# A change to a kernel

A Trainium2 kernel in raw Bass. Each change is traced through the code before it is run; then its result is given, and at the end why.

## The inputs

From the reference program:

~~~python
D_MODEL = 1024
BATCH = 1
SEQ = 1024
DEPTH = 1
MIX_WIDTH = D_MODEL
POOL_WIDTH = MIX_WIDTH // 2
SGU_WIDTH = MIX_WIDTH - POOL_WIDTH
POOL_WINDOWS = (2, 4, 8, 16)
POOL_GROUPS = len(POOL_WINDOWS)
POOL_GROUP_DIM = POOL_WIDTH // POOL_GROUPS
SGU_CHUNK = 128
SGU_HEADS = 4
SGU_HEAD_DIM = SGU_WIDTH // SGU_HEADS
IN_PROJ_WIDTH = POOL_WIDTH + 2 * SGU_WIDTH
PEER_HEADS = 8
PEER_N_KEYS = 128
PEER_N_EXPERTS = PEER_N_KEYS * PEER_N_KEYS
PEER_D_KEY = 256
PEER_HALF = PEER_D_KEY // 2
PEER_TOPK = 16
PEER_TOKEN_BLOCK = 128
N_MOD = 6
EPS = 1e-6
kernel_name = "hybrid_pool_sgu_peer_adaln"
_drawn_inputs = setup_inputs
def setup_inputs(seed: int = 0) -> dict:
    key = jax.random.key(seed)
    ks = jax.random.split(key, 20)
    f = jnp.float32
    D = D_MODEL
    L = DEPTH
    nrm = lambda k, shape, s: jax.random.normal(k, shape, f) * s
    return {
        "x": nrm(ks[0], (BATCH, SEQ, D), 1.0),
        "c": nrm(ks[1], (BATCH, D), 1.0),
        "w_ada": nrm(ks[2], (L, D, N_MOD * D), 0.5 * D ** -0.5),
        "b_ada": nrm(ks[3], (L, N_MOD * D), 0.02),
        "g_norm1": 1.0 + nrm(ks[4], (L, D), 0.05),
        "w_in": nrm(ks[5], (L, D, IN_PROJ_WIDTH), D ** -0.5),
        "w_pool": nrm(ks[6], (L, POOL_GROUPS, POOL_GROUP_DIM, POOL_GROUP_DIM), POOL_GROUP_DIM ** -0.5),
        "pool_scale": 1.0 + nrm(ks[7], (L, POOL_WIDTH), 0.1),
        "sgu_ln_g": 1.0 + nrm(ks[8], (L, SGU_WIDTH), 0.05),
        "sgu_ln_b": nrm(ks[9], (L, SGU_WIDTH), 0.02),
        "w_spatial": nrm(ks[10], (L, SGU_HEADS, SGU_CHUNK, SGU_CHUNK), SGU_CHUNK ** -0.5),
        "b_spatial": 1.0 + nrm(ks[11], (L, SGU_HEADS, SGU_CHUNK), 0.05),
        "w_out": nrm(ks[12], (L, MIX_WIDTH, D), MIX_WIDTH ** -0.5),
        "g_norm2": 1.0 + nrm(ks[13], (L, D), 0.05),
        "w_query": nrm(ks[14], (L, D, PEER_HEADS * PEER_D_KEY), D ** -0.5),
        "sub_keys": nrm(ks[15], (L, PEER_HEADS, 2, PEER_N_KEYS, PEER_HALF), PEER_HALF ** -0.5),
        "expert_down": nrm(ks[16], (L, PEER_N_EXPERTS, D), D ** -0.5),
        "expert_up": nrm(ks[17], (L, PEER_N_EXPERTS, D), PEER_HEADS ** -0.5),
        "g_final": 1.0 + nrm(ks[18], (D,), 0.05),
    }
def setup_inputs(seed=0):
    import zlib
    import numpy as np
    out = dict(_drawn_inputs(seed))
    spreads = {}
    factors = {'g_norm1': 2.98,
     'pool_scale': 2.839,
     'sgu_ln_g': 6.421,
     'sgu_ln_b': 27.971,
     'b_spatial': 4.462,
     'g_norm2': 14.271}
    for name, (base, spread) in spreads.items():
        noise = np.random.default_rng([zlib.crc32(name.encode()), seed]).standard_normal(out[name].shape)
        drawn = base * np.exp(spread * noise) if base else spread * noise
        out[name] = __import__('jax').numpy.asarray(drawn.astype(out[name].dtype))
    for name, factor in factors.items():
        out[name] = (out[name] * factor).astype(out[name].dtype)
    return out
~~~

## The kernel

This version passes the check below. Parts that the changes do not touch are left out, as marked.

~~~python
from contextlib import ExitStack
import numpy as np
import concourse.bass as bass
from concourse import mybir
F32 = mybir.dt.float32
U32 = mybir.dt.uint32
ALU = mybir.AluOpType
ACT = mybir.ActivationFunctionType
AX_X = mybir.AxisListType.X
P = 128
D = 1024
SEQ = 1024
TILES = SEQ // P
KC = D // P
HALF = 512
QUADS = 4
QROWS = P // QUADS
QCOLS = D // QUADS
POOL_WINDOWS = (2, 4, 8, 16)
GROUPS = len(POOL_WINDOWS)
HALO = max(POOL_WINDOWS)
IN_WIDTH = 3 * HALF
N_MOD = 6
SHIFT1, SCALE1, GATE1, SHIFT2, SCALE2, GATE2 = range(N_MOD)
HEADS = 8
SIDES = 2 * HEADS
KEYS = 128
TOPK = 16
SLOTS = HEADS * TOPK
EPS = 1e-6
LOWEST = -3.0e38
PAIR = 2
PAIRS = HEADS // PAIR
TURNS = TILES * PAIRS
TURN = PAIR * TOPK
GATHERS = TURN // QUADS
SIDE = KC * P + KEYS
RING_MIX = 7
RING = 9
RING_WORK = 6
MIX_TILES = 2
LATE_SLOT = 268
LATE_ORDER = (4, 5, 7, 8, 6, 0, 1, 2, 3)
ADA_STAGE = (0, 1, 0, 1, 0, 0)
ADA_FILL = (1, 1, 2, 2, 3, 4)
ROOT1, FACTOR1, SCALE_H, TURN_H, COPY_H = 0, 1, 2, 3, 4
PROJECT_V, NORM_V, ROOT_V, SCALE_V = 5, 9, 10, 12
PROJECT_A, PROJECT_U, SPATIAL, COPY_A, COPY_U = 9, 13, 14, 13, 21
WINDOWS, MEANS, GATED, POOLED, COPY_Y, PROJECT_OUT, RESIDUAL = 21, 22, 23, 24, 25, 25, 34
MIX_STEPS = RESIDUAL + 1
MIX_HEAD = PROJECT_A
MIX_AT = {1: -MIX_HEAD, 2: 31, 3: 70, 4: 109, 5: 150, 6: 190, 7: 230}
SCALE_W_SLOTS = (3, 6, 9, 12)
STATS2, ROOT2, NORM2, TURN_H2, COPY_H2 = 0, 1, 2, 3, 4
PREP_AT = [45, 36, 28] + [24] * (TILES - 3)
SCALE_SLOT, ADD_SLOT, SQUARE_SLOT, PAIR_SUM_SLOT, ROOT_SLOT, NORM_SLOT = 0, 3, 5, 7, 9, 11
END_LATER = [0, 10] + [0] * (TILES - 2)
SPLIT_SLOT = SLOTS * TILES - PAIR * PAIR * GATHERS
SPLIT_SCALE, SPLIT_ADD, SPLIT_SQUARE, SPLIT_PAIR, SPLIT_ROOT, SPLIT_NORM = 1, 3, 5, 7, 9, 11
ENDS = [(t, 0, QUADS) for t in range(TILES - 1)] + [(TILES - 1, 0, 2), (TILES - 1, 2, QUADS)]
KEPT_FROM = 3
TO_END_SLOT = 80
ROWS_STEP, SUM_STEP, GATE_STEP, SPREAD_STEP = 14, 15, 17, 18
ROUTE_STEPS = 19
EXP_SLOT, MOVE_SLOT = 11, 19
SIDES_BEFORE = (20, 15, 10, 5)
SIDES_CLOSE = (17, 13, 9, 5)
ROUTE_AT = [None, 2, 28, 50, 74, 98]
for _t in range(1, TILES):
    ROUTE_AT += [SLOTS * _t + s for s in (2, 28, 68, 94)][:2 if _t == TILES - 1 else 4]
HELD_FROM = 11
ROUTE_AT[HELD_FROM] = 289
ROUTINGS = [(0, (0,)), (0, (1,))] + [(e, tuple(range(PAIR))) for e in range(1, TURNS)]
HEAD_GATHERS = TOPK // QUADS
BATCHES = [((0, 1), (2,), (3,), (4,))]
BATCHES += [((PAIRS * t + 1, PAIRS * t + 2), (PAIRS * t + 3, PAIRS * t + 4)) for t in range(1, TILES)]
def head_range(heads, each):
    return slice(heads[0] * each, (heads[-1] + 1) * each)
C_IDENT = 0
C_QUADS = C_IDENT + P
C_IOTA = C_QUADS + P
C_OWN = C_IOTA + TOPK
C_EPS = C_OWN + QUADS
C_ALL = C_EPS + 1
def shape_constants():
    out = np.zeros((P, C_ALL), np.float32)
    s, t = np.arange(P)[:, None], np.arange(P)[None, :]
    out[:, C_IDENT:C_IDENT + P] = np.eye(P)
    out[:, C_QUADS:C_QUADS + P] = s % QROWS == t % QROWS
    out[:, C_IOTA:C_IOTA + TOPK] = np.arange(TOPK)
    out[:, C_OWN:C_OWN + QUADS] = s // QROWS == np.arange(QUADS)
    out[:, C_EPS] = EPS
    return out
def first_tile_constants():
    s, t = np.arange(P)[:, None], np.arange(P)[None, :]
    factors = [np.broadcast_to(1.0 / np.minimum(t + 1.0, w), (P, P)) for w in POOL_WINDOWS]
    return np.concatenate(factors + [s <= t], axis=1).astype(np.float32)
class Slot:
    def __init__(self, g, routing, group, column, segment):
        self.g, self.routing, self.group, self.column, self.segment = g, routing, group, column, segment
        self.tile, self.s = g // SLOTS, g % SLOTS
        self.ring = g % RING_MIX if g < LATE_SLOT else LATE_ORDER[g % RING]
        self.fill, self.before = 0, None
        self.first = self.last = self.opens = False
def slot_table():
    table, starts = [], []
    for t in range(TILES):
        for n, routings in enumerate(BATCHES[t]):
            for group in range(QUADS):
                starts.append((len(table), t, group))
                of_group = [(r, ROUTINGS[r][0] % PAIRS, i) for r in routings
                            for i in range(GATHERS)[head_range(ROUTINGS[r][1], HEAD_GATHERS)]]
                for m, (r, q, i) in enumerate(of_group):
                    x = Slot(len(table), r, group, (group * PAIRS + q) * GATHERS + i, len(starts) - 1)
                    x.first = n == 0 and group % 2 == 0 and m == 0
                    x.last = n == len(BATCHES[t]) - 1 and m == len(of_group) - 1
                    x.opens = group == 0 and (m == 0 or of_group[m - 1][0] != r)
                    table.append(x)
    fills, last = [0] * RING, [None] * RING
    for x in table:
        fills[x.ring] += 1
        x.fill, x.before = fills[x.ring], last[x.ring]
        last[x.ring] = x.g
    return table, starts
TABLE, SEGMENTS = slot_table()
FIRST_SIDES = {2: 4, 3: 5}
SIDE_BUFS = 3
SIDE_AT = {(ROUTE_AT[e] - (SIDES_CLOSE if e == HELD_FROM else SIDES_BEFORE)[b]): (e, b)
           for e in range(2, TURNS) for b in range(4)}
assert len(SIDE_AT) == 4 * (TURNS - 2)
def streamed(e):
    return e < HELD_FROM
def side_order():
    order, load_of, held_now, count = {}, {}, [], 0
    for e in range(TURNS):
        q = e % PAIRS if e // PAIRS % 2 == 0 else PAIRS - 1 - e % PAIRS
        own = [4 * q + b for b in range(4)]
        if streamed(e):
            there = [side for side, _ in held_now if side in own]
            own = there + [side for side in own if side not in there]
        for b, side in enumerate(own):
            order[e, b] = side
            if not streamed(e) or (e == 0 and b >= 2):
                continue
            if side not in dict(held_now):
# ... lines 146 to 149 left out
SIDE_OF, LOAD_OF = side_order()
FIRST_USE, LAST_USE = {}, {}
# ... lines 152 to 154 left out
def wide_bank_uses():
# ... lines 156 to 159 left out
    for t in range(1, TILES):
        uses += [(SLOTS * (t - 1) + PREP_AT[t - 1] + TURN_H2 + 2 * half, ("turn", t, half)) for half in range(2)]
        uses += [(SLOTS * t + PAIR_SUM_SLOT + END_LATER[t], ("pair", t - 1))]
    uses += [(SPLIT_SLOT + SPLIT_PAIR, ("pair", TILES - 1)), (SLOTS * TILES, ("pair", TILES))]
    taken = {g + i for g, _ in uses for i in range(2)}
    for e in range(1, TURNS):
        g = ROUTE_AT[e] + MOVE_SLOT
        while g in taken or g + 1 in taken:
            g += 1
        taken |= {g, g + 1}
# ... lines 170 to 172 left out
WIDE_USE, WIDE_AT = wide_bank_uses()
def build(nc, x, w_ada, b_ada, columns, w_in, w_pool, pool_scale, w_spatial_t, b_spatial, w_out, g_norm2,
          sides, experts, g_final, constants, first_constants, x1_dram, out):
    with ExitStack() as ctx:
        def sb(name, shape, dt=F32):
            return ctx.enter_context(nc.sbuf_tensor(name, shape, dt))
        def sem(name):
            return ctx.enter_context(nc.semaphore(name))
# ... lines 181 to 186 left out
        ada_stage = [work[:, i * KC * D:(i + 1) * KC * D].rearrange("p (k n) -> p k n", k=KC) for i in range(2)]
        ring = [work[:, r * 2 * D:(r + 1) * 2 * D] for r in range(RING_WORK)] + [more_ring[:, :]]
        at_sides = RING_WORK * 2 * D
        ring += [weights[:, SIDES * SIDE:SIDES * SIDE + 2 * D], work[:, at_sides:at_sides + 2 * D]]
        side_buf = [work[:, at_sides + i * SIDE:at_sides + (i + 1) * SIDE] for i in range(2)]
        at_spread = at_sides + 2 * SIDE
# ... lines 193 to 212 left out
        end = HALO + P
# ... lines 214 to 219 left out
        a_t = sb("a_t", [P, GROUPS, end])
        diag = sb("diag", [P, RING, QROWS])
        diag_flat = diag[:, :, :].rearrange("p r t -> p (r t)")
        ones, tril_t = diag_flat[:, 0:P], diag_flat[:, P:2 * P]
        wide = sb("wide", [P, 3 * HALF])
        score = wide[:, 0:HALF].rearrange("p (b k) -> p b k", b=4)
        cand = wide[:, HALF:2 * HALF].rearrange("p (h k) -> p h k", h=PAIR)
        cand2 = wide[:, 2 * HALF:3 * HALF].rearrange("p (h k) -> p h k", h=PAIR)
        score2 = wide[:, 2 * HALF:3 * HALF].rearrange("p (b k) -> p b k", b=4)
        first_factors = wide[:, 2 * HALF:3 * HALF].rearrange("p (g t) -> p g t", g=GROUPS)
# ... lines 230 to 233 left out
        top_f = sb("top_f", [P, 4, TOPK])
        sel_f = sb("sel_f", [P, 2, PAIR, TOPK])
        found = sb("found", [P, 2, PAIR, TOPK])
        best = sb("best", [P, PAIR, TOPK])
        logits = sb("logits", [P, TURN])
        expd = sb("expd", [P, TURN])
        chosen = sb("chosen", [P, 2, TURN])
        chosen_own = sb("chosen_own", [P, QUADS, 2 * TURN])
        gate = sb("gate", [P, QUADS, PAIRS * GATHERS])
        gate_flat = gate[:, :, :].rearrange("p g i -> p (g i)")
        act_in = sb("act_in", [P, TURN])
        act_out = sb("act_out", [P, TURN])
        weight = sb("weight", [P, TURN])
        top_i = sb("top_i", [P, 4, TOPK], U32)
        sel = sb("sel", [P, PAIR, TOPK], U32)
        sel_ab = sb("sel_ab", [P, 2, PAIR, TOPK], U32)
        expert_rows = sb("expert_rows", [P, QUADS, PAIRS * GATHERS], U32)
        rows_flat = expert_rows[:, :, :].rearrange("p g i -> p (g i)")
        const = sb("const", [P, C_ALL])
# ... lines 253 to 267 left out
        c_act = sb("c_act", [P, KC])
        stat = sb("stat", [P, 24])
        v_stats = sb("v_stats", [P, 6])
        v_mean_var = sb("v_mean_var", [P, 2])
        h2_stats = sb("h2_stats", [P, 2, 6])
        h2_mean_var = sb("h2_mean_var", [P, 2])
        sums = sb("sums", [P, 2, PAIR])
        ps_sum = ctx.enter_context(nc.psum_tensor("ps_sum", [P, QUADS, QCOLS], F32))
        ps_mod = ps_sum[:, :, :].rearrange("p g n -> p (g n)")
        ps_small = ctx.enter_context(nc.psum_tensor("ps_small", [P, HALF], F32))
        ps_s = ps_small[:, P:2 * P]
        ps_mod1 = ps_small[:, 0:2 * KC]
        ps_wide = ctx.enter_context(nc.psum_tensor("ps_wide", [P, HALF], F32))
        ps_m01 = ctx.enter_context(nc.psum_tensor("ps_m01", [P, D], F32))
        ps_m2 = ctx.enter_context(nc.psum_tensor("ps_m2", [P, HALF], F32))
        ps_m3 = ctx.enter_context(nc.psum_tensor("ps_m3", [P, HALF], F32))
        ps_v, ps_a, ps_u, ps_sgu, ps_y = ps_m2, ps_m3, ps_m01[:, 0:HALF], ps_m01[:, HALF:D], ps_m2
        ps_out = [ps_m01[:, 0:HALF], ps_m3[:, :]]
        ps_x1 = ps_m01[:, :].rearrange("p (g n) -> p g n", g=QUADS)
        ps_moved, ps_pair = ps_wide[:, 0:2 * TURN], ps_wide[:, 0:QUADS]
        s_cols = sem("columns_loaded")
        s_const = sem("const_loaded")
        s_first = sem("first_constants_loaded")
        s_b_ada = sem("b_ada_rows_loaded")
        s_gate2_b = sem("gate2_bias_loaded")
        s_ada_w = [sem(f"ada_stage{i // 2}_half{i % 2}_loaded") for i in range(4)]
        s_w_in = [sem(f"w_in_{n}_loaded") for n in "vau"]
        s_w_out = [sem(f"w_out{n}_loaded") for n in range(2)]
        s_small = sem("small_weights_loaded")
        s_g2 = sem("g_norm2_loaded")
        s_gf = sem("g_final_loaded")
        s_x = sem("x_loaded")
        s_x1n = sem("x1_next_loaded")
        s_x1f = sem("x1_final_loaded")
        s_x1k = [sem(f"x1_kept{i}_loaded") for i in range(2)]
        s_x1q = sem("x1_brought_to_end")
        s_x1_st = sem("x1_stored")
        s_out = sem("out_stored")
        s_side = [sem(f"side_buffer{i}_loaded") for i in range(SIDE_BUFS)]
        s_side0 = sem("first_sides_in_ring_loaded")
# ... lines 308 to 363 left out
        s_row = [sem(f"expert_row{r}_landed") for r in range(RING)]
        s_free = sem("ring_slots_used")
        s_dots = sem("dots_ready")
        s_gelu = sem("gelu_ready")
        s_weight = sem("weights_ready")
        s_diag = sem("diags_ready")
        s_scaled = sem("sums_scaled")
        s_added = sem("residual_added")
        s_ssq3 = sem("final_squares_ready")
        s_rms3 = sem("final_factor_ready")
        s_final = sem("y_ready")
        s_spare = sem("spare_root_taken")
        x_v = x.rearrange("b (t p) d -> (b t) p d", p=P)
        out_v = out.rearrange("b (t g k) (c n) -> (b t) c k g n", g=QUADS, k=QROWS, c=QUADS)
        x1_rows = x1_dram.rearrange("t (g k) (c n) -> t c k g n", g=QUADS, c=QUADS)
        block = ctx.enter_context(nc.Block())
        def quarter(c):
            return slice(c * QROWS, (c + 1) * QROWS)
        def mixer_steps(g):
            return [(t, g - at) for t, at in MIX_AT.items() if 0 <= g - at < MIX_STEPS]
        def side_weights(e, b):
            if (e, b) in LOAD_OF:
                buf = side_buf[LOAD_OF[e, b] % SIDE_BUFS]
            else:
                buf = held[SIDE_OF[e, b]] if e else ring[FIRST_SIDES[b]]
            return buf[:, 0:KC * P].rearrange("p (k n) -> p k n", k=KC), buf[:, KC * P:SIDE]
        def ps_query(n):
            return (ps_m2, ps_m3)[n % 2][:, 0:P] if n < 4 else ps_small[:, 0:P]
        @block.sync
        def _(sp):
            sp.dma_start(cols[:, :], columns).then_inc(s_cols, 16)
            def load_ada(m, half):
                if m == GATE1:
                    sp.wait_ge(s_acc, 4 * half + 4)
                elif m > GATE1:
                    sp.wait_ge(s_acc, (m - 2 if m < GATE2 else SCALE2) * KC + 4 * half + 4)
                part = ada_stage[ADA_STAGE[m]][:, 4 * half:4 * half + 4, :]
                sp.dma_start(part, w_ada[m, half]).then_inc(s_ada_w[2 * ADA_STAGE[m] + half], 16)
            def load_x(t):
                if t:
                    sp.wait_ge(s_x1, t)
                sp.dma_start(x_buf[:, :], x_v[t]).then_inc(s_x, 16)
            def store_x1(t):
                sp.wait_ge(s_x1, t + 1)
                sp.dma_start(x1_dram[t], h_buf[:, :]).then_inc(s_x1_st, 16)
            def load_side(e, b):
                n = LOAD_OF[e, b]
                if n >= SIDE_BUFS:
                    before = LAST_USE[n - SIDE_BUFS]
                    sp.wait_ge(s_score, 4 * before[0] + before[1] + 1)
                sp.dma_start(side_buf[n % SIDE_BUFS], sides[SIDE_OF[e, b]]).then_inc(s_side[n % SIDE_BUFS], 16)
            def load_x1_next(t):
                sp.wait_ge(s_x1_st, 16 * (t + 1))
                if t >= KEPT_FROM:
                    if t < KEPT_FROM + 2:
                        sp.wait_ge(s_x1, TILES)
                    else:
                        sp.wait_ge(s_x1q, t - KEPT_FROM - 1)
                    sp.dma_start(x1_kept[t][:, :], x1_dram[t]).then_inc(s_x1k[t % 2], 16)
                    return
                if t >= 2:
                    sp.wait_ge(s_out, 64 * (t - 1))
                else:
                    sp.wait_ge(s_scaled_w, len(SCALE_W_SLOTS))
                    sp.wait_ge(s_x1_gated, 1)
                sp.dma_start(h2_next[:, :], x1_dram[t]).then_inc(s_x1n, 16)
            def load_x1_final(t):
                if t == 0:
                    sp.wait_ge(s_pooled, 5)
                elif t == 1:
                    sp.wait_ge(s_pooled, TILES)
                else:
                    sp.wait_ge(s_added, t)
                for c in range(QUADS):
                    sp.dma_start(x1_fin[quarter(c), :, :], x1_rows[t, c]).then_inc(s_x1f, 16)
            def store_out(n):
                t, first, end = ENDS[n]
                sp.wait_ge(s_final, n + 1)
                for c in range(QUADS):
                    sp.dma_start(out_v[t, c][:, first:end, :], y[quarter(c), first:end, :]).then_inc(s_out, 16)
            sp.dma_start(const[:, :], constants).then_inc(s_const, 16)
            load_x(0)
# ... lines 446 to 460 left out
            for m in (GATE1, SHIFT2, SCALE2):
                sp.dma_start(totals[m][0:1, :], b_ada[m * D:(m + 1) * D].unsqueeze(0)).then_inc(s_b_ada, 16)
            load_ada(GATE1, 0)
            load_ada(GATE1, 1)
# ... lines 465 to 471 left out
            for c in range(QUADS):
                at = GATE2 * D + c * QCOLS
                sp.dma_start(gate2[quarter(c), :], b_ada[at:at + QCOLS].partition_broadcast(QROWS)).then_inc(s_gate2_b, 16)
                sp.dma_start(gf[quarter(c), :],
                             g_final[c * QCOLS:(c + 1) * QCOLS].partition_broadcast(QROWS)).then_inc(s_gf, 16)
            sp.wait_ge(s_acc, (SHIFT2 + 1) * KC)
            for b in range(2):
                load_side(0, b)
            for b in range(2, 4):
                sp.dma_start(ring[FIRST_SIDES[b]][:, 0:SIDE], sides[b]).then_inc(s_side0, 16)
            load_x(1)
            store_x1(0)
            load_ada(GATE2, 0)
            load_ada(GATE2, 1)
            for n in range(2, 6 + SIDE_BUFS):
                load_side(*FIRST_USE[n])
            for g in range(TILES * SLOTS):
                t, s = g // SLOTS, g % SLOTS
                for tile, at in MIX_AT.items():
                    if g == at + RESIDUAL and tile < TILES - 1:
# ... lines 492 to 497 left out
                            for n in range(4 * q, 4 * q + 4):
                                sp.dma_start(held[n], sides[n]).then_inc(s_held[q == PAIRS - 1], 16)
                    if tile == 4 and g == at + MEANS + 1:
                        load_x1_final(0)
                    if tile == TILES - 1 and g == at + POOLED + 1:
                        load_x1_final(1)
                if g - 4 in SIDE_AT and SIDE_AT[g - 4] in LOAD_OF:
                    n = LOAD_OF[SIDE_AT[g - 4]]
                    if LAST_USE[n] == SIDE_AT[g - 4] and n + SIDE_BUFS in FIRST_USE:
                        load_side(*FIRST_USE[n + SIDE_BUFS])
                if t and s == ADD_SLOT + 1 and MIX_TILES <= t < KEPT_FROM:
                    load_x1_final(t)
                if t and s == NORM_SLOT + END_LATER[t] + 1:
                    store_out(t - 1)
                if t + 1 < TILES - 1 and s == PREP_AT[t] - 8:
                    load_x1_next(t + 1)
                if g == SPLIT_SLOT + SPLIT_NORM + 1:
                    store_out(TILES - 1)
            store_out(TILES)
            sp.wait_ge(s_out, 64 * (TILES + 1))
        @block.gpsimd
        def _(pool):
            nc.gpsimd.memset(a_t[:, :, 0:HALO], 0.0).then_inc(s_halo0, 1)
            for row in (gate1, shift2, scale2):
                nc.gpsimd.memset(row[:, :], 0.0).then_inc(s_zero, 1)
            pool.wait_ge(s_acc, N_MOD * KC)
            for x in TABLE:
                if x.opens:
                    pool.wait_ge(s_placed, x.routing + 1)
                if x.g == LATE_SLOT:
                    pool.wait_ge(s_o, TILES)
                if x.before is not None:
                    pool.wait_ge(s_free, x.before + 1)
                elif x.ring == RING - 1:
                    pool.wait_ge(s_score, 4 * HELD_FROM)
                elif x.ring in FIRST_SIDES.values():
                    pool.wait_ge(s_score, 4)
                nc.gpsimd.indirect_dma_start(
                    ring[x.ring], None, experts,
                    bass.IndirectOffsetOnAxis(ap=rows_flat[:, x.column:x.column + 1], axis=0),
                ).then_inc(s_row[x.ring], 16)
        @block.tensor
        def _(pe):
            def columns_of(m):
                pe.wait_ge(s_acc, KC * (m + 1))
                for k in range(KC):
                    last = nc.tensor.matmul(ps_mod1[:, m * KC + k:m * KC + k + 1],
                                            totals[m][:, k * P:(k + 1) * P], ones[:, 0:1], start=True, stop=True)
                last.then_inc(s_mod1_ps, 1)
            def mod_rows(m):
                pe.wait_ge(s_acc, KC * (m + 1))
                for n in range(2):
                    part = slice(n * HALF, (n + 1) * HALF)
                    if m > GATE1:
                        pe.wait_ge(s_mod, 2 * (min(m, SCALE2 + 1) - GATE1) - 1 + n)
                    nc.tensor.matmul(ps_mod[:, part], ones, totals[m][:, part], start=True, stop=True).then_inc(s_mod_ps, 1)
            def mixer(n, t):
                if n == TURN_H:
# ... lines 556 to 558 left out
                    for k in range(KC):
                        last = nc.tensor.transpose(ps_m01[:, k * P:(k + 1) * P], h_buf[:, k * P:(k + 1) * P], ident)
                        if k % 4 == 3:
                            last.then_inc(s_tr, 1)
                if PROJECT_V <= n < PROJECT_V + 4:
# ... lines 564 to 571 left out
                    if k0 == 0 and t == 5:
                        pe.wait_ge(s_ssq3, QUADS)
                    for k in (k0, k0 + 1):
                        last = nc.tensor.matmul(ps_v[:, :], h_t[:, k, :], w_in_sb[:, 0, k, :],
                                                start=(k == 0), stop=(k == KC - 1))
                    if k0 == KC - 2:
                        last.then_inc(s_v, 1)
                if PROJECT_A <= n < PROJECT_A + GROUPS:
# ... lines 580 to 584 left out
                    for k in range(KC):
                        last = nc.tensor.matmul(ps_a[:, g * P:(g + 1) * P], w_in_sb[:, 1, k, g * P:(g + 1) * P],
                                                h_t[:, k, :], start=(k == 0), stop=(k == KC - 1))
                    if g == GROUPS - 1:
# ... lines 589 to 635 left out
            def turn_h2(t, half):
# ... lines 637 to 645 left out
                for k in range(4 * half, 4 * half + 4):
                    last = nc.tensor.transpose(ps_wide[:, k % 4 * P:(k % 4 + 1) * P], source[:, k * P:(k + 1) * P], ident)
                last.then_inc(s_wide_ps, 1)
            def spread_h2(k, half):
                start, t, group = SEGMENTS[k]
                source, use = h2_next if t and start % SLOTS == 0 else h2_cur, WIDE_USE["copy", k, half]
                if t:
                    pe.wait_ge(s_h2, t)
                else:
                    pe.wait_ge(s_first_h2, half + 1)
                if t and start % SLOTS:
                    pe.wait_ge(s_h2c, t)
                pe.wait_ge(s_wide_sb, use)
                nc.tensor.matmul(ps_wide[:, :], quads[quarter(group), :],
                                 source[quarter(group), half * HALF:(half + 1) * HALF],
                                 start=True, stop=True).then_inc(s_wide_ps, 1)
            def query(e, b, half):
# ... lines 663 to 681 left out
                for k in range(4 * half, 4 * half + 4):
                    last = nc.tensor.matmul(ps_query(n), w_q[:, k, :], h2_t[:, k, :],
                                            start=(k == 0), stop=(k == KC - 1))
                if half:
                    last.then_inc(s_q, 1)
            def scores(e, b):
                n = 4 * e + b
                _, keys = side_weights(e, b)
                pe.wait_ge(s_q_sb, n + 1)
                if n:
                    pe.wait_ge(s_score_sb, n)
                else:
                    pe.wait_ge(s_mod1, 3)
                nc.tensor.matmul(ps_s, q_t[:, n % 2, :], keys, start=True, stop=True).then_inc(s_score, 1)
            def move_choices(r):
                pe.wait_ge(s_route, ROUTE_STEPS * (r + 1))
                pe.wait_ge(s_wide_sb, WIDE_USE["moved", r])
                own = chosen_own[:, :, :].rearrange("p g (e i j) -> p j (g e) i", e=2, j=QUADS)
                moved = ps_moved.rearrange("p (x i) -> p x i", i=GATHERS)
                part = head_range(ROUTINGS[r][1], HEAD_GATHERS)
                for j in range(QUADS):
                    last = nc.tensor.matmul(moved[quarter(j), :, part], quad_rows, own[:, j, :, part],
                                            start=True, stop=True)
                last.then_inc(s_wide_ps, 1)
            def add_expert(x):
                if x.s == 0 and x.tile:
                    pe.wait_ge(s_scaled, x.tile)
                if x.g == 0:
                    pe.wait_ge(s_gate2, 1)
                pe.wait_ge(s_diag, x.g + 1)
                for c in range(QUADS):
                    last = nc.tensor.matmul(ps_sum[quarter(c), x.group, :], diag[:, x.ring, :],
                                            ring[x.ring][:, D + c * QCOLS:D + (c + 1) * QCOLS],
                                            start=x.first, stop=x.last, skip_group_check=True)
                last.then_inc(s_free, 1)
            def bring_x1(t):
                if t == TILES - 1:
                    pe.wait_ge(s_x1, TILES)
                else:
                    pe.wait_ge(s_x1k[t % 2], 16 * ((t - KEPT_FROM) // 2 + 1))
                if t == KEPT_FROM:
                    pe.wait_ge(s_x1, TILES)
                else:
                    pe.wait_ge(s_added, t)
                for g in range(QUADS):
                    for c in range(QUADS):
                        last = nc.tensor.matmul(ps_x1[quarter(c), g, :], ident[:, quarter(g)],
                                                x1_kept[t][:, c * QCOLS:(c + 1) * QCOLS], start=True, stop=True)
                last.then_inc(s_x1q, 1)
            def pair_sum(n):
                t, first, end = ENDS[n]
                pe.wait_ge(s_ssq3, QUADS * t + end)
                pe.wait_ge(s_wide_sb, WIDE_USE["pair", n])
                nc.tensor.matmul(ps_pair[:, first:end], quads, stat[:, 8 + first:8 + end],
                                 start=True, stop=True).then_inc(s_wide_ps, 1)
            def side(e, b):
                query(e, b, 0)
                query(e, b, 1)
# ... lines 740 to 744 left out
            pe.wait_ge(s_masked, 1)
            nc.tensor.matmul(ps_wide[:, :], ones, w_sp_t[:, :], start=True, stop=True).then_inc(s_row_sums, 1)
            for n in range(TURN_H + 1, PROJECT_U):
                if n != SPATIAL:
# ... lines 749 to 778 left out
            for b in range(2, 4):
                side(1, b)
                scores(1, b)
            for x in TABLE:
                for tile, n in mixer_steps(x.g):
                    mixer(n, tile)
# ... lines 785 to 808 left out
        def _(act):
# ... lines 810 to 856 left out
            def copy_mod(m):
                row = (gate1, shift2, scale2)[m - GATE1]
                for n in range(2):
                    act.wait_ge(s_mod_ps, 2 * (m - GATE1) + 1 + n)
                    nc.scalar.copy(row[:, n * HALF:(n + 1) * HALF], ps_mod[:, n * HALF:(n + 1) * HALF]).then_inc(s_mod, 1)
            def root2(t):
                act.wait_ge(s_stats2, 3 * (t + 1))
                nc.scalar.activation(stat[:, 4:5], stat[:, 3:4], ACT.Sqrt, bias=eps).then_inc(s_root2, 1)
            def copy_h2_t(t, half):
                if t:
                    act.wait_ge(s_q, 4 * PAIRS * t)
                act.wait_ge(s_wide_ps, WIDE_USE["turn", t, half] + 1)
                nc.scalar.copy(h2_t_flat[:, half * HALF:(half + 1) * HALF], ps_wide[:, :]).then_inc(s_wide_sb, 1)
            def copy_spread(k, half):
                if k >= 2:
                    act.wait_ge(s_dots, SEGMENTS[k - 1][0])
                act.wait_ge(s_wide_ps, WIDE_USE["copy", k, half] + 1)
                nc.scalar.copy(h2_spread[k % 2][:, half * HALF:(half + 1) * HALF], ps_wide[:, :]).then_inc(s_wide_sb, 1)
            def copy_query(e, b):
                n = 4 * e + b
                act.wait_ge(s_q, n + 1)
                if n >= 2:
                    act.wait_ge(s_score, n - 1)
                nc.scalar.copy(q_t[:, n % 2, :], ps_query(n)).then_inc(s_q_sb, 1)
            def copy_score(e, b):
                act.wait_ge(s_score, 4 * e + b + 1)
                if e:
                    act.wait_ge(s_route, ROUTE_STEPS * e + 2)
                nc.scalar.copy(score[:, SIDE_OF[e, b] % 4, :], ps_s).then_inc(s_score_sb, 1)
            def exp_logits(r):
                part = head_range(ROUTINGS[r][1], TOPK)
                act.wait_ge(s_route, ROUTE_STEPS * r + 10)
                nc.scalar.activation(expd[:, part], logits[:, part], ACT.Exp).then_inc(s_exp, 1)
            def expert_weight(x):
# ... lines 891 to 901 left out
                if x.before is not None:
                    act.wait_ge(s_free, x.before + 1)
                nc.scalar.mul(diag[:, x.ring, :], quad_rows, weight[:, s:s + 1]).then_inc(s_diag, 1)
            def square3(n):
                t, first, end = ENDS[n]
                act.wait_ge(s_added, n + 1)
                for g in range(first, end):
                    if t or g:
                        act.wait_ge(s_ssq3, QUADS * t + g)
                    nc.scalar.activation(ps_m2[:, 0:QCOLS], y[:, g, :], ACT.Square,
                                         accum_out=stat[:, 8 + g:9 + g]).then_inc(s_ssq3, 1)
            def root3(n):
                _, first, end = ENDS[n]
                act.wait_ge(s_wide_ps, WIDE_USE["pair", n] + 1)
                nc.scalar.activation(stat[:, 12 + first:12 + end], ps_pair[:, first:end], ACT.Sqrt, bias=eps,
                                     scale=1.0 / D).then_inc(s_wide_sb, 1)
            for n in range(COPY_Y):
# ... lines 919 to 939 left out
            for b in range(4):
# ... lines 941 to 943 left out
                copy_score(1, b)
            for x in TABLE:
                expert_weight(x)
                for tile, n in mixer_steps(x.g):
# ... lines 948 to 952 left out
                    if x.g - 1 == at and what[0] == "turn":
                        copy_h2_t(*what[1:])
                if x.tile + 1 < TILES and x.s == PREP_AT[x.tile] + ROOT2:
                    root2(x.tile + 1)
                if x.g - 2 in SIDE_AT:
                    copy_query(*SIDE_AT[x.g - 2])
                if x.g - 4 in SIDE_AT:
                    copy_score(*SIDE_AT[x.g - 4])
                if x.g - EXP_SLOT in ROUTE_AT:
                    exp_logits(ROUTE_AT.index(x.g - EXP_SLOT) + 1)
                if x.tile and x.s == SQUARE_SLOT + END_LATER[x.tile]:
                    square3(x.tile - 1)
                if x.tile and x.s == ROOT_SLOT + END_LATER[x.tile]:
                    root3(x.tile - 1)
                if x.g == SPLIT_SLOT + SPLIT_SQUARE:
                    square3(TILES - 1)
                if x.g == SPLIT_SLOT + SPLIT_ROOT:
                    root3(TILES - 1)
            act.wait_ge(s_ssq3, QUADS * (TILES - 1) + 2)
            nc.scalar.activation(stat[:, 20:21], eps, ACT.Sqrt, bias=eps).then_inc(s_spare, 1)
            square3(TILES)
            root3(TILES)
        @block.vector
        def _(dve):
            nc.vector.memset(ones, 1.0).then_inc(s_ones, 1)
            dve.wait_ge(s_cact, 1)
            def sum_ada(m, halves=(0, 1)):
                stage, total, base = ada_stage[ADA_STAGE[m]], totals[m], KC * m
                rows = m in (GATE1, SHIFT2, SCALE2)
                for half in halves:
                    dve.wait_ge(s_ada_w[2 * ADA_STAGE[m] + half], 16 * ADA_FILL[m])
                    for k in range(4 * half, 4 * half + 4):
                        if k == 0 and m == GATE1:
                            dve.wait_ge(s_b_ada, 48)
                        if k == 0 and m == GATE2:
                            dve.wait_ge(s_mixed, 1)
                            dve.wait_ge(s_y, 1)
                        if k == 0 and not rows:
                            step = nc.vector.tensor_scalar(total, stage[:, k, :], c_act[:, k:k + 1], None, ALU.mult)
                        else:
                            if k:
# ... lines 994 to 998 left out
            def mod1_columns():
                dve.wait_ge(s_mod1_ps, 2)
                nc.vector.tensor_tensor(shift1[:, :], ps_mod1[:, 0:KC], b_shift1, ALU.add).then_inc(s_mod1, 1)
                nc.vector.tensor_tensor(scale1[:, :], ps_mod1[:, KC:2 * KC], b_scale1, ALU.add).then_inc(s_mod1, 1)
                dve.wait_ge(s_mod1, 2)
                nc.vector.scalar_tensor_tensor(out=scale1[:, :], in0=scale1[:, :], scalar=1.0, in1=g1_cols,
                                               op0=ALU.add, op1=ALU.mult).then_inc(s_mod1, 1)
            def small_weights():
                dve.wait_ge(s_small, 64)
                dve.wait_ge(s_first, 32)
                w_sp_v = w_sp_t[:, :].rearrange("p (g t) -> p g t", g=GROUPS)
                nc.vector.tensor_tensor(w_sp_v, w_sp_v, tril_t.unsqueeze(1).to_broadcast([P, GROUPS, P]),
                                        ALU.mult).then_inc(s_masked, 1)
                nc.vector.tensor_tensor(w_pool_sb[:, :], w_pool_sb[:, :], pool_scale_row, ALU.mult).then_inc(s_w_pool, 1)
            def gating_bias():
                dve.wait_ge(s_row_sums, 1)
                for g in range(GROUPS):
                    last = nc.vector.scalar_tensor_tensor(out=sgu_bias[:, g, :], in0=ps_wide[:, g * P:(g + 1) * P],
                                                          scalar=ln_b[:, g:g + 1], in1=sgu_bias[:, g, :],
                                                          op0=ALU.mult, op1=ALU.add)
                last.then_inc(s_bias, 1)
            def scale_w_out(n):
                dve.wait_ge(s_o, 1)
                dve.wait_ge(s_mod, 2)
                part = w_out_sb[:, 2 * n:2 * n + 2, :]
                nc.vector.tensor_tensor(part, part, gate1[:, :].unsqueeze(1).to_broadcast([P, 2, D]),
                                        ALU.mult).then_inc(s_scaled_w, 1)
            def gate2_rows():
                dve.wait_ge(s_mod_ps, 8)
                dve.wait_ge(s_gate2_b, 64)
                for c in range(QUADS):
                    rows = quarter(c)
                    last = nc.vector.tensor_tensor(gate2[rows, :], ps_sum[rows, c, :], gate2[rows, :], ALU.add)
                last.then_inc(s_gate2, 1)
            def pool_windows(t):
# ... lines 1034 to 1160 left out
            def norm2(t):
                source, target = x1_kept[t] if t >= KEPT_FROM else h2_next, h2_next
                dve.wait_ge(s_root2, t + 1)
                if t >= KEPT_FROM:
                    dve.wait_ge(s_out, 64 * (t - 1))
                nc.vector.reciprocal(stat[:, 5:6], stat[:, 4:5]).then_inc(s_norm2, 1)
                dve.wait_ge(s_norm2, 2 * t)
                nc.vector.scalar_tensor_tensor(out=target[:, :], in0=source[:, :], scalar=stat[:, 5:6],
                                               in1=scale2[:, :], op0=ALU.mult, op1=ALU.mult).then_inc(s_norm2, 1)
                dve.wait_ge(s_norm2, 2 * t + 1)
                nc.vector.tensor_tensor(target[:, :], target[:, :], shift2[:, :], ALU.add).then_inc(s_h2, 1)
            def route_step(n, r):
# ... lines 1173 to 1224 left out
                elif n == 11:
                    for i in heads:
                        for e2, onehot in enumerate((cand, cand2)):
                            last = nc.vector.tensor_tensor(
                                onehot[:, i, :].rearrange("p (k a) -> p k a", a=TOPK),
                                sel_f[:, e2, i, :].unsqueeze(2).to_broadcast([P, TOPK, TOPK]),
                                iota16.unsqueeze(1).to_broadcast([P, TOPK, TOPK]), ALU.is_equal)
                elif n == 12:
                    for i in heads:
                        for e2, onehot in enumerate((cand, cand2)):
                            v = onehot[:, i, :].rearrange("p (k a) -> p k a", a=TOPK)
                            last = nc.vector.tensor_tensor(
                                v, v, top_f[:, 2 * i + e2, :].unsqueeze(1).to_broadcast([P, TOPK, TOPK]), ALU.mult)
                elif n == 13:
                    for e2, onehot in enumerate((cand, cand2)):
# ... lines 1240 to 1252 left out
                elif n == GATE_STEP:
                    last = nc.vector.tensor_tensor(
                        chosen[:, 1, :].rearrange("p (h k) -> p h k", h=PAIR)[:, part, :], exp_v,
                        sums[:, 1, part].unsqueeze(2).to_broadcast([P, len(heads), TOPK]), ALU.mult)
                elif n == SPREAD_STEP and len(heads) == PAIR:
                    both = chosen[:, :, :].rearrange("p e s -> p (e s)")
                    last = nc.vector.tensor_tensor(
                        chosen_own[:, :, :], both.unsqueeze(1).to_broadcast([P, QUADS, 2 * TURN]),
                        own_group.unsqueeze(2).to_broadcast([P, QUADS, 2 * TURN]), ALU.mult)
                elif n == SPREAD_STEP:
                    for e2 in range(2):
                        last = nc.vector.tensor_tensor(
                            chosen_own[:, :, e2 * TURN + flat.start:e2 * TURN + flat.stop],
                            chosen[:, e2, flat].unsqueeze(1).to_broadcast([P, QUADS, TOPK]),
                            own_group.unsqueeze(2).to_broadcast([P, QUADS, TOPK]), ALU.mult)
                last.then_inc(s_route, 1)
            def place_choices(r):
                e, heads = ROUTINGS[r]
                part = head_range(heads, HEAD_GATHERS)
                dve.wait_ge(s_wide_ps, WIDE_USE["moved", r] + 1)
                moved = ps_moved.rearrange("p (g e i) -> p e g i", g=QUADS, e=2)
                columns = slice(e % PAIRS * GATHERS + part.start, e % PAIRS * GATHERS + part.stop)
                nc.vector.tensor_copy(expert_rows[:, :, columns], moved[:, 0, :, part]).then_inc(s_placed, 1)
                nc.vector.tensor_copy(gate[:, :, columns], moved[:, 1, :, part]).then_inc(s_wide_sb, 1)
            def dot(x):
                dve.wait_ge(s_row[x.ring], 16 * x.fill)
                if x.g == SEGMENTS[x.segment][0]:
                    dve.wait_ge(s_wide_sb, WIDE_USE["copy", x.segment, 1] + 1)
                down = ring[x.ring][:, 0:D]
                nc.vector.tensor_tensor_reduce(down, down, h2_spread[x.segment % 2], 1.0, 0.0, ALU.mult, ALU.add,
                                               act_in[:, x.g % TURN:x.g % TURN + 1]).then_inc(s_dots, 1)
            def take_h2(t):
                dve.wait_ge(s_h2, t)
                dve.wait_ge(s_wide_ps, max(WIDE_USE["copy", k, 1] + 1 for k in range(len(SEGMENTS))
                                           if SEGMENTS[k][0] <= t * SLOTS))
                nc.vector.tensor_copy(h2_cur[:, :], h2_next[:, :]).then_inc(s_h2c, 1)
            def scale_sums(n):
                t, first, end = ENDS[n]
                dve.wait_ge(s_free, SLOTS * (t + 1) if end == QUADS else SPLIT_SLOT)
                if t + 1 < TILES:
                    dve.wait_ge(s_h2c, t + 1)
                else:
                    dve.wait_ge(s_out, 64 * t)
                nc.vector.tensor_tensor(y[:, first:end, :], ps_sum[:, first:end, :],
                                        gate2[:, :].unsqueeze(1).to_broadcast([P, end - first, QCOLS]),
                                        ALU.mult).then_inc(s_scaled, 1)
            def add_residual2(n):
                t, first, end = ENDS[n]
                dve.wait_ge(s_scaled, n + 1)
                if t >= KEPT_FROM:
                    dve.wait_ge(s_x1q, t - KEPT_FROM + 1)
                    x1_end = ps_x1
                else:
                    dve.wait_ge(s_x1f, 64 * (t + 1))
                    x1_end = x1_fin
                part = y[:, first:end, :]
                nc.vector.tensor_tensor(part, part, x1_end[:, first:end, :], ALU.add).then_inc(s_added, 1)
            def normalize(n):
                _, first, end = ENDS[n]
                dve.wait_ge(s_wide_sb, WIDE_USE["pair", n] + 1)
                nc.vector.reciprocal(stat[:, 16 + first:16 + end], stat[:, 12 + first:12 + end]).then_inc(s_rms3, 1)
                dve.wait_ge(s_rms3, n + 1)
                if n == 0:
                    dve.wait_ge(s_gf, 64)
                for g in range(first, end):
                    last = nc.vector.scalar_tensor_tensor(out=y[:, g, :], in0=y[:, g, :], scalar=stat[:, 16 + g:17 + g],
                                                          in1=gf[:, :], op0=ALU.mult, op1=ALU.mult)
                last.then_inc(s_final, 1)
            sum_ada(SHIFT1, (0,))
            mixer(FACTOR1, 0)
# ... lines 1323 to 1345 left out
            gate2_rows()
            for x in TABLE:
                dot(x)
                if x.tile and x.s == SCALE_SLOT:
# ... lines 1350 to 1379 left out
def kernel(x, c, w_ada, b_ada, g_norm1, w_in, w_pool, pool_scale, sgu_ln_g, sgu_ln_b, w_spatial, b_spatial,
# ... lines 1381 to 1384 left out
    def as_columns(v):
        return np.asarray(v).reshape(-1, P).T
# ... lines 1387 to 1408 left out
    handles = [nc.dram_tensor(name, a.shape, F32, kind="ExternalInput").ap() for name, a in arrays.items()]
    x1_dram = nc.dram_tensor("x1_scratch", (TILES, P, D), F32).ap()
    out = nc.dram_tensor("out", (1, SEQ, D), F32, kind="ExternalOutput").ap()
# ... lines 1412 to 1415 left out
~~~

## The check

Each version is built for the chip and then run in the instruction-level simulator with its race detector on. The run must end, and the outputs must be finite and agree with the reference within bounds. A version can fail by a data race, a semaphore race, a deadlock, NaN or inf, wrong values, a read of memory that it has not written, or a refusal by the build. The simulator fills memory that was never written with NaN and refuses most reads of bytes that still belong to an earlier tile. The race detector takes semaphore waits and drains, with what follows from them, as order. Queue order serves between TensorE's matmuls and transposes, except in the row-tile case below; on another engine it does not order a compute instruction's write after an earlier compute instruction's read, whatever the distance. It also counts as data races, when nothing orders them, two engines on one PSUM bank and 32-partition quadrant, reads included; two matmuls from different row tiles of one tiling mode into one bank and quadrant; and two Pool instructions in which different Q7 cores both read or both write the same 16 partitions, the cores being counted from each operand's start partition. A wait on an engine's compute instruction covers its earlier compute instructions. Most reads of SBUF or PSUM bytes last written under another tensor's name are refused, padding included.

## Change 1, to the kernel above

~~~diff
--- before.py
+++ after.py
@@ -55,9 +55,9 @@
 PREP_AT = [45, 36, 28] + [24] * (TILES - 3)
 SCALE_SLOT, ADD_SLOT, SQUARE_SLOT, PAIR_SUM_SLOT, ROOT_SLOT, NORM_SLOT = 0, 3, 5, 7, 9, 11
 END_LATER = [0, 10] + [0] * (TILES - 2)
-SPLIT_SLOT = SLOTS * TILES - PAIR * PAIR * GATHERS
+SPLIT_SLOT = SLOTS * TILES - PAIR * GATHERS
 SPLIT_SCALE, SPLIT_ADD, SPLIT_SQUARE, SPLIT_PAIR, SPLIT_ROOT, SPLIT_NORM = 1, 3, 5, 7, 9, 11
-ENDS = [(t, 0, QUADS) for t in range(TILES - 1)] + [(TILES - 1, 0, 2), (TILES - 1, 2, QUADS)]
+ENDS = [(t, 0, QUADS) for t in range(TILES - 1)] + [(TILES - 1, 0, QUADS - 1), (TILES - 1, QUADS - 1, QUADS)]
 KEPT_FROM = 3
 TO_END_SLOT = 80
 ROWS_STEP, SUM_STEP, GATE_STEP, SPREAD_STEP = 14, 15, 17, 18
@@ -112,7 +112,7 @@
                             for i in range(GATHERS)[head_range(ROUTINGS[r][1], HEAD_GATHERS)]]
                 for m, (r, q, i) in enumerate(of_group):
                     x = Slot(len(table), r, group, (group * PAIRS + q) * GATHERS + i, len(starts) - 1)
-                    x.first = n == 0 and group % 2 == 0 and m == 0
+                    x.first = n == 0 and m == 0 and (group % 2 == 0 or (t, group) == (TILES - 1, QUADS - 1))
                     x.last = n == len(BATCHES[t]) - 1 and m == len(of_group) - 1
                     x.opens = group == 0 and (m == 0 or of_group[m - 1][0] != r)
                     table.append(x)
@@ -123,6 +123,7 @@
         last[x.ring] = x.g
     return table, starts
 TABLE, SEGMENTS = slot_table()
+LAST_GROUP = {x.g for x in TABLE if (x.tile, x.group) == (TILES - 1, QUADS - 1)}
 FIRST_SIDES = {2: 4, 3: 5}
 SIDE_BUFS = 3
 SIDE_AT = {(ROUTE_AT[e] - (SIDES_CLOSE if e == HELD_FROM else SIDES_BEFORE)[b]): (e, b)
@@ -283,6 +284,7 @@
         ps_m3 = ctx.enter_context(nc.psum_tensor("ps_m3", [P, HALF], F32))
         ps_v, ps_a, ps_u, ps_sgu, ps_y = ps_m2, ps_m3, ps_m01[:, 0:HALF], ps_m01[:, HALF:D], ps_m2
         ps_out = [ps_m01[:, 0:HALF], ps_m3[:, :]]
+        ps_last = ps_m3[:, 0:QCOLS]
         ps_x1 = ps_m01[:, :].rearrange("p (g n) -> p g n", g=QUADS)
         ps_moved, ps_pair = ps_wide[:, 0:2 * TURN], ps_wide[:, 0:QUADS]
         s_cols = sem("columns_loaded")
@@ -379,6 +381,11 @@
         block = ctx.enter_context(nc.Block())
         def quarter(c):
             return slice(c * QROWS, (c + 1) * QROWS)
+        def store_last(queue, quarters):
+            t, first, last = ENDS[TILES]
+            queue.wait_ge(s_final, TILES + 1)
+            for c in quarters:
+                queue.dma_start(out_v[t, c][:, first:last, :], y[quarter(c), first:last, :]).then_inc(s_out, 16)
         def mixer_steps(g):
             return [(t, g - at) for t, at in MIX_AT.items() if 0 <= g - at < MIX_STEPS]
         def side_weights(e, b):
@@ -513,7 +520,7 @@
                     load_x1_next(t + 1)
                 if g == SPLIT_SLOT + SPLIT_NORM + 1:
                     store_out(TILES - 1)
-            store_out(TILES)
+            store_last(sp, range(QUADS // 2))
             sp.wait_ge(s_out, 64 * (TILES + 1))
         @block.gpsimd
         def _(pool):
@@ -710,7 +717,8 @@
                     pe.wait_ge(s_gate2, 1)
                 pe.wait_ge(s_diag, x.g + 1)
                 for c in range(QUADS):
-                    last = nc.tensor.matmul(ps_sum[quarter(c), x.group, :], diag[:, x.ring, :],
+                    sums_of = ps_last if x.g in LAST_GROUP else ps_sum[:, x.group, :]
+                    last = nc.tensor.matmul(sums_of[quarter(c), :], diag[:, x.ring, :],
                                             ring[x.ring][:, D + c * QCOLS:D + (c + 1) * QCOLS],
                                             start=x.first, stop=x.last, skip_group_check=True)
                 last.then_inc(s_free, 1)
@@ -968,10 +976,11 @@
                     square3(TILES - 1)
                 if x.g == SPLIT_SLOT + SPLIT_ROOT:
                     root3(TILES - 1)
-            act.wait_ge(s_ssq3, QUADS * (TILES - 1) + 2)
+            act.wait_ge(s_ssq3, QUADS * TILES - 1)
             nc.scalar.activation(stat[:, 20:21], eps, ACT.Sqrt, bias=eps).then_inc(s_spare, 1)
             square3(TILES)
             root3(TILES)
+            store_last(act, range(QUADS // 2, QUADS))
         @block.vector
         def _(dve):
             nc.vector.memset(ones, 1.0).then_inc(s_ones, 1)
@@ -1293,7 +1302,8 @@
                     dve.wait_ge(s_h2c, t + 1)
                 else:
                     dve.wait_ge(s_out, 64 * t)
-                nc.vector.tensor_tensor(y[:, first:end, :], ps_sum[:, first:end, :],
+                sums_of = ps_last.unsqueeze(1) if n == TILES else ps_sum[:, first:end, :]
+                nc.vector.tensor_tensor(y[:, first:end, :], sums_of,
                                         gate2[:, :].unsqueeze(1).to_broadcast([P, end - first, QCOLS]),
                                         ALU.mult).then_inc(s_scaled, 1)
             def add_residual2(n):
~~~

### Trace

**Step 1. The hunks.**
- `SPLIT_SLOT` goes from 1024-32 = 992 to 1024-16 = 1008. `ENDS[7]` becomes (7,0,3) and `ENDS[8]` becomes (7,3,4).
- `x.first` is also set for tile 7, group 3, first batch, m = 0.
- `LAST_GROUP` is the set of slots of tile 7, group 3.
- `ps_last = ps_m3[:, 0:QCOLS]` is a view of the `ps_m3` bank, 1 KiB of its 2 KiB.
- `store_last` sends quarters of y group 3 on a given queue, after `s_final` 9, and increments `s_out`.
- SP calls it for quarters 0 and 1 in place of `store_out(TILES)`.
- `add_expert` targets `ps_last` for the slots in `LAST_GROUP`.
- ACT waits for `s_ssq3` 31 before the spare root, and ends with `store_last` for quarters 2 and 3.
- `scale_sums` reads `ps_last` when n is 8.

**Step 2. Slot numbers.** Tile 7 has the batches (29,30) and (31,32). Each group of a batch has 2*8 = 16 slots. The first batch puts groups 0 to 3 at 896, 912, 928 and 944. The second puts them at 960, 976, 992 and 1008. `LAST_GROUP` is therefore 944..959 and 1008..1023. Groups 0 to 2 are complete when 1008 slots are done, which is exactly the new `SPLIT_SLOT`.

**Step 3. Do accumulation bits stay right?** In `ps_sum`, groups 0 and 1 fill one bank, and groups 2 and 3 the other. Group 2 starts its bank at slot 928 as before. For group 3, slot 944 has n = 0, m = 0 and (7,3), so `start=True` on each of the four quarters clears that quarter of the `ps_m3` bank. Slots 945..959 and 1008..1023 add, and `x.last` falls at 1023. For tiles 0 to 6 the tuple test is false, so group 3 still relies on group 2's start.

Could another start hit `ps_m3` between 944 and 1023? `ps_query` uses `ps_m3` only for n < 4. The mixer of tile 7 ends at 230+34 = 264. `bring_x1` writes `ps_m01`, and `pair_sum` writes `ps_wide`. No printed writer remains, so the partial sum survives the 48 slots between its halves.

**Step 4. Is the first write of `ps_m3` at 944 ordered after its old readers?** The readers are ACT copies of `ps_a` in the mixer and of `ps_query` for n = 1 and n = 3, and DVE reads of `ps_out[1]` in the mixer. PE passed `pe.wait_ge(s_x1, TILES)` in `bring_x1(3)`, whose result `add_residual2(3)` needs long before slot 944. It also waits for `s_diag` 945, an ACT instruction after all of ACT's mixer copies and these two query copies. The residual body is left out, but DVE's dots come after it in program order. These old readers are behind waits.

**Step 5. Bank conflict at the split.** From slot 1009 DVE may run `scale_sums(7)`, which reads `ps_sum[:, 0:3, :]`, hence both banks. PE meanwhile writes slots 1008..1023. Were group 3 still in `ps_sum`, bank 1 would be shared by two engines. It is in `ps_last`, another bank. `dve.wait_ge(s_free, ... SPLIT_SLOT)` with end = 3 waits for 1008, covering the last write of group 2 at 1007. ACT's `square3(7)` writes `ps_m2`, a third bank, and `add_residual2(7)` reads `ps_m01`. The banks are disjoint.

**Step 6. The second end.** `scale_sums(8)` has end = 4, so it waits for `s_free` 1024, after the last write of `ps_last`. Shapes: output y[:, 3:4, :] is [128,1,256], `ps_last.unsqueeze(1)` is [128,1,256], and the gate broadcast is [128,1,256]. One PSUM input goes to VectorE, which the Trainium skill's PSUM page allows. It reads bytes that PE wrote under the name `ps_m3`: 4 quarters times 256 columns, all of them. y group 3 was last read by the store of tile 6, covered by `s_out` 448 = 64*7. Store 7 in flight reads groups 0 to 2 only.

**Step 7. Squares and roots.** `square3(7)` runs g = 0, 1, 2 and brings `s_ssq3` from 28 to 31. `pair_sum(7)` waits for 28+3 = 31 and reads stat 8..10. The spare root waits for 32-1 = 31, which is reachable. `square3(8)` waits for 28+3 = 31 and gives 32. `pair_sum(8)` waits for 32, reads column 11 and writes `ps_pair[:, 3:4]`. `root3(8)` writes stat 15, and `normalize(8)` uses stat 19. `stat[:, 20:21]` is separate. N = 1 matmuls already appear in `columns_of`.

**Step 8. Do engines block each other in the last 16 slots?** The DVE and PE lines that place the end steps are left out; the constants give DVE 1009, 1011 and 1019, and PE 1015. ACT's printed positions are 1013 and 1017, SP's 1020. All are below 1024. DVE at 1009 has issued dot 1009 and waits for adds up to 1007. Those need diags up to 1007. How many dots a weight group takes is in the left-out part of `expert_weight`. With seven ring rows at g < 268, it cannot be as long as 32 without blocking earlier. The new positions have the same phase modulo 16 as 993..1003, so a group length dividing 16 sees no change. DVE at 1019 waits for ACT's root at 1017, for which dots up to 1019 are already issued. ACT at 1013 waits for `s_added` 8, given at DVE 1011. No cycle appears.

**Step 9. Order in the wide bank.** `("pair", 7)` moves from 999 to 1015, and `("pair", 8)` is at 1024. The last routing move starts near 924+19 = 943. The last segment starts at 1008, and `dot(1008)` needs its copy, so its copies come earlier. The sorted use order remains copies, pair 7, pair 8. The full list of `wide_bank_uses` is left out, but the phase modulo 16 is again 7, so the collision pattern with copies is not new. `root3(7)` increments `s_wide_sb` before pair 8 waits for it.

**Step 10. Is the two-queue store a semaphore race?** Stores 0 to 6 give 448 and store 7 gives 64. SP's last two DMAs give 32 and ACT's two give 32. The sum is 576 = 64*9, the final wait, which can pass only with every increment in. The Trainium skill's DMA page warns that DMAs sharing a semaphore can fill each other's counts; here the wait is for the whole total. The DVE wait for 448 before `scale_sums(7)` passes before `s_final` 8, so no later store can contribute to it; its repetition for n = 8 asks for a value already reached.

**Step 11. Store contents.** Both queues wait for `s_final` 9, raised by the only instruction of `normalize(8)` on group 3. Quarters 0,1 and 2,3 partition the rows. `store_out(7)` at SP slot 1020 sends groups 0..2. All of tile 7 is stored once. Issue from ACT is HWDGE, legal for a plain copy by the Trainium skill's DMA page. SP waits for completion before ending.

**Step 12. Matmul target.** `sums_of[quarter(c), :]` is a 32-partition, 256-column output in one bank, starting at partitions 0, 32, 64 and 96. The contraction is over 128 rows, so only column tiles differ; no row-tile conflict arises.

**Step 13. Weighing.** No fault was found. The riskiest new access is PE writing group 3 during DVE's read of groups 0 to 2, closed by `ps_last` lying in the `ps_m3` bank, with `s_free` at `SPLIT_SLOT` = 1008 for the rest. What remains uncertain is the left-out placement of the end steps and the length of a weight group. The forecast is that the version passes.

Verdict before the run: it passes the check (chance of passing: 88 in 100).

### Result

The version passed the check. It also gave the right result on a Trainium2 chip.

## Why change 1 passed

A near version failed with a data race:

~~~text
PsumBankConflict: PSUM bank conflict (core 0): DVE READ(ps_sum) and the earlier PE WRITE(ps_sum) both use PSUM bank 1, partitions 0-31, and nothing orders them: the earlier instruction is PE instruction #6469 and engine DVE is only synchronized with PE instructions through #6468.
Prior Instruction I-13188 :  PE Matmult wait:S[diags_ready]>=1009 out=[dt.float32@ps_sum_set+768:[[1024, 32], [1, 256]]] in=[dt.float32@work_set+9216:[[16640, 128], [1, 256]], dt.float32@diag_set+128:[[288, 128], [1, 32]]] start_tensor_calc=False stop_tensor_calc=False tile_size=(128, 32) tile_position=(0, 0) 
[cut]
~~~

From that version to this one:

~~~diff
--- before.py
+++ after.py
@@ -113,5 +113,5 @@
                 for m, (r, q, i) in enumerate(of_group):
                     x = Slot(len(table), r, group, (group * PAIRS + q) * GATHERS + i, len(starts) - 1)
-                    x.first = n == 0 and group % 2 == 0 and m == 0
+                    x.first = n == 0 and m == 0 and (group % 2 == 0 or (t, group) == (TILES - 1, QUADS - 1))
                     x.last = n == len(BATCHES[t]) - 1 and m == len(of_group) - 1
                     x.opens = group == 0 and (m == 0 or of_group[m - 1][0] != r)
@@ -124,4 +124,5 @@
     return table, starts
 TABLE, SEGMENTS = slot_table()
+LAST_GROUP = {x.g for x in TABLE if (x.tile, x.group) == (TILES - 1, QUADS - 1)}
 FIRST_SIDES = {2: 4, 3: 5}
 SIDE_BUFS = 3
@@ -284,4 +285,5 @@
         ps_v, ps_a, ps_u, ps_sgu, ps_y = ps_m2, ps_m3, ps_m01[:, 0:HALF], ps_m01[:, HALF:D], ps_m2
         ps_out = [ps_m01[:, 0:HALF], ps_m3[:, :]]
+        ps_last = ps_m3[:, 0:QCOLS]
         ps_x1 = ps_m01[:, :].rearrange("p (g n) -> p g n", g=QUADS)
         ps_moved, ps_pair = ps_wide[:, 0:2 * TURN], ps_wide[:, 0:QUADS]
@@ -716,5 +718,6 @@
                 pe.wait_ge(s_diag, x.g + 1)
                 for c in range(QUADS):
-                    last = nc.tensor.matmul(ps_sum[quarter(c), x.group, :], diag[:, x.ring, :],
+                    sums_of = ps_last if x.g in LAST_GROUP else ps_sum[:, x.group, :]
+                    last = nc.tensor.matmul(sums_of[quarter(c), :], diag[:, x.ring, :],
                                             ring[x.ring][:, D + c * QCOLS:D + (c + 1) * QCOLS],
                                             start=x.first, stop=x.last, skip_group_check=True)
@@ -1300,5 +1303,6 @@
                 else:
                     dve.wait_ge(s_out, 64 * t)
-                nc.vector.tensor_tensor(y[:, first:end, :], ps_sum[:, first:end, :],
+                sums_of = ps_last.unsqueeze(1) if n == TILES else ps_sum[:, first:end, :]
+                nc.vector.tensor_tensor(y[:, first:end, :], sums_of,
                                         gate2[:, :].unsqueeze(1).to_broadcast([P, end - first, QCOLS]),
                                         ALU.mult).then_inc(s_scaled, 1)
~~~

The place most likely to break is the early end of tile 7. `scale_sums(7)` waits only for `s_free` at `SPLIT_SLOT` = 1024 - 16 = 1008. It then reads `ps_sum[:, 0:3, :]` while PE may go on with slots 1008..1023 of group 3.

The near version kept group 3 in `ps_sum`. The named write waits for `diags_ready` >= 1009, so it belongs to slot 1008. It goes to `ps_sum` column 768, partitions 0-31. A bank holds 512 fp32, so columns 512..1023 are bank 1, shared with group 2 in columns 512..767, which DVE reads. DVE was ordered only through PE #6468; the write is #6469.

The deciding rule is that two engines may not be on one PSUM bank and 32-partition quadrant unordered, even in disjoint columns. The check and the message state it, and the Trainium skill's PSUM page describes the hardware collision.

Here `sums_of = ps_last if x.g in LAST_GROUP else ps_sum[:, x.group, :]` moves group 3 to the `ps_m3` bank. The new `x.first` term starts that bank at slot 944, since group 2's start no longer clears its bits. `scale_sums(8)` reads `ps_last` after `s_free` 1024. In the kernel before the change, the split at 992 read only groups 0 and 1, which are bank 0.

The trace in hindsight. The forecast was right. Step 5 decided it: DVE's read touches both `ps_sum` banks while PE writes group 3, and only the separate bank keeps them apart. Step 3 supplied the other half, the new start at slot 944 and the 48 slots (960..1007) with no printed writer of that bank. Steps 4, 8 and 9 rested partly on left-out lines: the residual body, the group length in `expert_weight`, and the full order in `wide_bank_uses`. The pass settles for the simulator that these bring no deadlock or race; the chip run gave the right result. Step 10's total, 448 + 64 + 32 + 32 = 576, recounts correctly.

To carry over. When a split point moves so that one engine reads finished PSUM groups while TensorE still accumulates another, check which bank each group lies in, not only its columns. If a group moves to its own bank, check that its first matmul there has the start flag.
